# A change to a kernel

A Trainium2 kernel in raw Bass. Each change is traced through the code before it is run; then its result is given, and at the end why.

## The inputs

From the reference program:

~~~python
D_MODEL = 1024
BATCH = 1
SEQ = 256
DEPTH = 2
N_A = DEPTH // 2
N_B = DEPTH - N_A
CONV_W = 3
N_HEADS = 8
HEAD_DIM = D_MODEL // N_HEADS
BLOCK = 256
TOPK = 3
Q_CHUNK = 32
ROT_DIM = HEAD_DIM // 4
ROPE_THETA = 500000.0
MEM_LEN = 256
MEM_HEADS = 4
MEM_HEAD_DIM = D_MODEL // MEM_HEADS
D_FF = ((8 * D_MODEL + 3 * 256 - 1) // (3 * 256)) * 256
EPS = 1e-6
DEPTH_2 = 1
DN_HEADS = 8
DN_HEAD_DIM = 128
DN_WIDTH = DN_HEADS * DN_HEAD_DIM
CONV_K = 5
CHUNK = 64
MLA_HEADS = 8
Q_LORA = 512
KV_LORA = 256
NOPE_DIM = 128
ROPE_DIM = 64
V_DIM = 128
QK_DIM = NOPE_DIM + ROPE_DIM
MLA_WIDTH = MLA_HEADS * V_DIM
ROPE_THETA_2 = 10000.0
Q_BLOCK = 128
N_EXPERTS = 16
CAPACITY_FACTOR = 2
D_EXPERT = 1024
N_BRANCHES = 2
N_MOD = 6
IN_SPLITS = (3 * DN_WIDTH,
             DN_WIDTH,
             2 * DN_HEADS,
             2 * DN_HEADS,
             Q_LORA,
             KV_LORA,
             ROPE_DIM,
             N_BRANCHES * D_MODEL)
N_IN = sum(IN_SPLITS)
def setup_inputs(seed=0):
    out = dict(first_inputs(seed))
    for name, value in second_inputs(seed + 1).items():
        if name != "x":
            out[name + "_2"] = value
    return out
def setup_inputs(seed=0):
    import zlib
    import numpy as np
    out = dict(_drawn_inputs(seed))
    spreads = {}
    factors = {'norm_mem': 8.0,
     'norm_memkv': 8.0,
     'norm_ffn': 3.278,
     'norm_final': 2.714,
     'kv_norm': 8.0,
     'b_mod_2': 4.165,
     'g_mix_2': 5.612,
     'a_log_2': 2.745,
     'dn_o_gain_2': 8.0,
     'q_gain_2': 8.0,
     'w_uq_2': 3.131,
     'kv_gain_2': 8.0,
     'g_ffn_2': 5.005}
    for name, (base, spread) in spreads.items():
        noise = np.random.default_rng([zlib.crc32(name.encode()), seed]).standard_normal(out[name].shape)
        drawn = base * np.exp(spread * noise) if base else spread * noise
        out[name] = __import__('jax').numpy.asarray(drawn.astype(out[name].dtype))
    for name, factor in factors.items():
        out[name] = (out[name] * factor).astype(out[name].dtype)
    return out
~~~

## The kernel

This version passes the check below. Parts that the changes do not touch are left out, as marked.

~~~python
import math
import concourse.bass as bass
import numpy as np
from concourse import mybir
ALU = mybir.AluOpType
ACT = mybir.ActivationFunctionType
F32 = mybir.dt.float32
F32R = mybir.dt.float32r
I32 = mybir.dt.int32
AX_X = mybir.AxisListType.X
P = 128
EPS = 1e-6
# ... lines 13 to 16 left out
BANK = 512
SEQ = 256
D = 1024
KT = D // P
TT = SEQ // P
D_FF = 2816
FT = D_FF // P
ROT = 32
# ... lines 25 to 31 left out
N_EXP = 16
CAP = 2 * SEQ // N_EXP
# ... lines 34 to 38 left out
class Queue:
# ... lines 40 to 42 left out
    def do(self, fn, *after):
        self.n += 1
        def run(e):
            for sem, value in after:
                e.wait_ge(sem, value)
            fn(e).then_inc(self.sem, 1)
        self.ops.append(run)
        return (self.sem, self.n)
    def raw(self, fn):
        self.ops.append(fn)
# ... lines 53 to 59 left out
    def link_but_one(self, ins, last=False):
# ... lines 61 to 64 left out
def build(nc, A, out):
    sbuf_at = {}
    top = [0]
    def place(name, shape, dt, offset=None):
        size = 4 * int(np.prod(shape[1:]))
        if offset is None:
            offset = top[0]
            top[0] += (size + 31) // 32 * 32
        sbuf_at[name] = offset
        return nc.alloc_sbuf_tensor_at(name, list(shape), dt, offset=BASE + offset)
    BASE = (nc.sbuf_base + 63) // 64 * 64
    S = {n: nc.alloc_semaphore(n) for n in (
# ... lines 77 to 79 left out
    raw_in = [nc.alloc_semaphore(f"raw_in{s}") for s in range(RING)]
# ... lines 81 to 85 left out
    bank = [nc.alloc_psum_tensor(f"bank{b}", [P, BANK], F32) for b in range(8)]
    G = bank[:4]
    X = bank[4:]
    raw = [place(f"w_raw{s}", [P, CHUNK_W], F32) for s in range(RING)]
    whi = [place(f"w_hi{s}", [P, CHUNK_W], F32R) for s in range(RING)]
    wlo = [place(f"w_lo{s}", [P, CHUNK_W], F32R, offset=sbuf_at[f"w_raw{s}"]) for s in range(RING)]
    side = [place(f"w_mod{s}", [P, 2, D], F32) for s in range(RING)]
    ident = place("ident", [P, P], F32)
# ... lines 94 to 96 left out
    neg_half = place("neg_half", [P, 4], F32)
# ... lines 98 to 100 left out
    rope1 = place("rope1", [ROT, 2, SEQ], F32)
# ... lines 102 to 105 left out
    xn = place("xn", [P, TT, D], F32)
# ... lines 107 to 120 left out
        return (S["act_evac"], st.evac_a)
    def dve_evacs():
        return (S["dve_evac"], st.evac_v)
    bank_free = [[] for _ in range(4)]
    def finish(rows_done):
        stored = nc.alloc_semaphore("stored")
# ... lines 127 to 133 stand in the diff
            e.wait_ge(stored, 16 * TT)
        sp.raw(store)
        with nc.Block() as block:
            for engine, queue in ((block.tensor, pe), (block.scalar, act), (block.vector, dve),
                                  (block.gpsimd, pool), (block.sync, sp)):
                def run(e, queue=queue):
                    for op in queue.ops:
                        op(e)
                engine(run)
# ... lines 143 to 155 left out
        (dst, src), = parts
# ... lines 157 to 161 left out
    def load_chunks(n, source, base, beside=None):
        def run(e):
            def one(c, u):
                slot = (base + u) % RING
                m = base + c
                e.wait_ge(S["chunk_used"], m + 1)
                for dst, src in halves(source(c, raw[slot])):
                    e.dma_start(dst, src).then_inc(raw_in[slot], 16)
                if beside and c in beside:
                    beside[c](e)
            if beside:
                for c in range(n):
                    one(c, c % RING)
            else:
                loop(e, n, one)
        sp.raw(run)
    def hi_split(e, m, slot):
# ... lines 179 to 181 left out
        e.activation(whi[slot][:, 0:w], raw[slot][:, 0:w], ACT.Copy).then_inc(S["hi_ready"], 1)
# ... lines 183 to 191 left out
    def gemm(n, source, pe_chunk, act_chunk=None, dve_chunk=None, ready=(), act_ready=(),
# ... lines 193 to 203 left out
        free = [list(bank_free[(b0 + c) % RING]) for c in range(RING)]
        for c in range(max(0, n - RING), n):
            bank_free[(b0 + c) % RING] = [(evac, e0 + c + 1)]
# ... lines 207 to 231 left out
        def runner(split, chunk, waits, sem, evbase, links, chain):
            def run(e):
                def one(c, u):
                    splits(e, c, u, split)
                    if chunk is not None:
                        if isinstance(c, int) and c == 0:
                            for s_, v_ in waits:
                                e.wait_ge(s_, v_)
                        e.wait_ge(S["chunk_used"], RING + base + c + 1)
                        ch = Chain(e, chain[0], chain[1] + c * links)
                        chunk(e, c, (u + b0) % RING, ch).then_inc(sem, 1)
                        assert ch.k == links, (ch.k, links)
                if chunk is not None and n >= 2 * RING:
                    for s_, v_ in waits:
                        e.wait_ge(s_, v_)
                loop(e, n, one)
            return run
# ... lines 249 to 259 left out
    def chunk_in_parts(source, parts, bk=None, act_chunk=None, dve_chunk=None, act_ready=(), dve_ready=(), dve_links=0, by_dve=False):
        base, ea, ev, slot = st.n, st.evac_a, st.evac_v, st.n % RING
        bk = st.bank if bk is None else bk
# ... lines 263 to 267 left out
        free = list(bank_free[bk])
        bank_free[bk] = [(S["dve_evac"], ev + 1) if by_dve else (S["act_evac"], ea + 1)]
# ... lines 270 to 314 left out
    def fm_chunk(bh, bl, width=256, kts=KT):
        def chunk(e, c, u, slot):
            for f in range(width // P):
                dst = G[u][:, f * SEQ:(f + 1) * SEQ]
                for k in range(kts):
                    if f == 0:
                        wait_tile(e, k)
                    lo, hi_ = k * width + f * P, k * width + (f + 1) * P
                    e.matmul(dst, whi[slot][:, lo:hi_], bh[:, k, :], start=(k == 0), stop=False)
                    e.matmul(dst, whi[slot][:, lo:hi_], bl[:, k, :], start=False, stop=False)
                    ins = e.matmul(dst, wlo[slot][:, lo:hi_], bh[:, k, :], start=False,
                                   stop=(k == kts - 1))
            return ins
        return chunk
    def tm_chunk(bh, bl, width=256, kts=KT):
        def chunk(e, c, u, slot):
            for t in range(TT):
                dst = G[u][:, t * width:(t + 1) * width]
                for k in range(kts):
                    if t == 0:
                        wait_tile(e, k)
                    xs = slice(t * P, (t + 1) * P)
                    w0, w1 = whi[slot][:, k * width:(k + 1) * width], wlo[slot][:, k * width:(k + 1) * width]
                    e.matmul(dst, bh[:, k, xs], w0, start=(k == 0), stop=False)
                    e.matmul(dst, bh[:, k, xs], w1, start=False, stop=False)
                    ins = e.matmul(dst, bl[:, k, xs], w0, start=False, stop=(k == kts - 1))
            return ins
# ... lines 342 to 366 left out
    def copy_tm(dst, width=256, first=0):
# ... lines 368 to 370 left out
    def add_tm(dst, width=256):
        def chunk(e, c, u, ch):
            d = dst[:, :, bass.ds(c * width, width)]
            return e.tensor_tensor(d, d, G[u][:, :].rearrange("p (t n) -> p t n", t=TT), ALU.add)
# ... lines 375 to 379 left out
    for n_, k_ in VROWS:
# ... lines 381 to 387 left out
    misc = nc.alloc_semaphore("vectors_in")
    mix_in = nc.alloc_semaphore("first_gain_in")
    x_in = nc.alloc_semaphore("x_in")
    pos_in = nc.alloc_semaphore("positions_in")
# ... lines 392 to 399 left out
    def load_vectors(e):
        for n_, k_ in VROWS[1:]:
# ... lines 402 to 410 left out
        for j, nm in enumerate(("positions", "positions_2")):
            e.dma_start(pos_i[:, j, :], A[nm].broadcast_to((ROPE_2, SEQ))).then_inc(pos_in, 16)
    MISC = (misc, 16 * (len(VROWS) + 4))
    t_ones = pool.do(lambda e: e.memset(ones[:, :], 1.0))
    t_nh = pool.do(lambda e: e.memset(neg_half[:, :], -0.5))
# ... lines 416 to 422 left out
    for sw, n_ in ((swap1, ROT), (swap2, ROPE_2)):
# ... lines 424 to 430 left out
    for n_ in range(4):
        dve.raw(lambda e, n_=n_: e.memset(small[:, 164 + n_:165 + n_], 0.0).then_inc(S["chunk_used"], 1))
    act.do(lambda e: e.activation(small[:, 160:161], neg_half[:, 0:1], ACT.Square), t_nh)
    for n_ in range(4):
        dve.raw(lambda e, n_=n_: e.memset(small[:, 179 + n_:180 + n_], 0.0).then_inc(S["act_evac"], 1))
        dve.raw(lambda e, n_=n_: e.memset(small[:, 168 + n_:169 + n_], 0.0).then_inc(S["dve_evac"], 1))
        dve.raw(lambda e, n_=n_: e.memset(small[:, 172 + n_:173 + n_], 0.0).then_inc(S["lo_ready"], 1))
# ... lines 438 to 441 left out
    def rstd_rows(src, ready, width, half=None, by_act=False):
# ... lines 443 to 448 left out
        b_ = act.do(lambda e: e.activation(xn[:, 1, 0:width], src[:, 1, :], ACT.Square,
                                           accum_out=ss[:, 1:2]), *(half or ready))
# ... lines 451 to 479 left out
    def split_features(toks, gain, bias, free, also=(), into=None, behind=None, whole=None):
# ... lines 481 to 513 left out
    def norm_to_features(src, ready, gain, bias, free, vector=None, whole=None):
# ... lines 515 to 518 left out
        return split_features(turn_rows(xn, rows), gain, bias, free, whole=whole)
    def attention(heads, kts, scale, score, v, pbuf, ptbuf, ready, causal=None, free=(), vector=None, beside=None):
# ... lines 521 to 530 left out
        def softmax(h, ts):
# ... lines 532 to 546 left out
            for t_ in range(TT):
                te = act.do(lambda e, t_=t_: e.activation(
                    p3[:, t_, :], src[:, t_, :], ACT.Exp, bias=nb[:, t_:t_ + 1], scale=scale,
                    accum_out=den[:, t_:t_ + 1]), t, *wfree)
# ... lines 551 to 633 left out
    mod_used = nc.alloc_semaphore("mod_used")
    side_in = [nc.alloc_semaphore(f"mod_in{s}") for s in range(RING)]
# ... lines 636 to 639 left out
        n_ = MOD_ORDER.index(v_)
# ... lines 641 to 647 left out
        n_ = MOD_ORDER.index(v_)
        free = list(bank_free[3]) + [t_cw] if j == 0 else []
# ... lines 650 to 668 left out
    mem_in = nc.alloc_semaphore("mem_in")
# ... lines 670 to 672 left out
    for t_ in range(TT):
# ... lines 674 to 714 left out
    for j, dst in enumerate((bpair[:, 0:8], bpair[:, 8:16], xgain)):
        dve.do(lambda e, j=j, dst=dst: e.tensor_copy(dst.rearrange("p (c h) -> p c h", h=2), by_pair[:, j, :, :]))
# ... lines 717 to 751 left out
    for j, (tab, n_) in enumerate(((rope1, ROT), (rope2, ROPE_2))):
# ... lines 753 to 774 left out
    def ffn(l, prepare=None, between=None, after_bank=None):
# ... lines 776 to 781 left out
        ta = act_evacs()
# ... lines 783 to 801 left out
        for b in DOWN_BANKS:
            t_, hf = b // 2, b % 2
# ... lines 804 to 812 left out
    down_bank = nc.alloc_semaphore("down_bank")
    down_n = {"n": 0}
    def down(n, source, beside, held):
        n0 = down_n["n"]
        down_n["n"] += 4
        free = [list(w) for w in bank_free]
        all_gated = dve_evacs()
        def chunk(e, c, u, slot):
            if c == 1:
                e.wait_ge(*all_gated)
            last = c == n - 1
            for kb in ([(kk, b) for b in DOWN_BANKS for kk in range(2)] if last else
                       [(kk, b) for kk in range(2) for b in DOWN_BANKS]):
                kk, b = kb
                if c == 0 and kk == 0:
                    for w in free[b]:
                        e.wait_ge(*w)
                k = 2 * c + kk
                for t_ in (b // 2,):
                    for hf in (b % 2,):
                        dst = G[2 * t_ + hf][:, :]
                        w0 = whi[slot][:, kk * D + hf * BANK:kk * D + (hf + 1) * BANK]
                        w1 = wlo[slot][:, kk * D + hf * BANK:kk * D + (hf + 1) * BANK]
                        xh, xl = a_hi[:, k, t_ * P:(t_ + 1) * P], a_lo[:, k, t_ * P:(t_ + 1) * P]
                        e.matmul(dst, xh, w0, start=(k == 0), stop=False)
                        e.matmul(dst, xh, w1, start=False, stop=False)
                        ins = e.matmul(dst, xl, w0, start=False, stop=(k == 2 * n - 1))
                if last and kk == 1 and b != DOWN_BANKS[-1]:
                    ins.then_inc(down_bank, 1)
            return ins
# ... lines 843 to 846 left out
    def gemm_straight(n, source, chunk, beside, held=0):
        base = st.n
        load_chunks(n, source, base, beside)
        def run_pe(e):
            for c in range(n):
                e.wait_ge(S["hi_ready"], base + c + 1)
                e.wait_ge(S["lo_ready"], RING + base + c + 1)
                chunk(e, c, c % RING, (base + c) % RING).then_inc(S["chunk_used"], 1)
        pe.raw(run_pe)
        def ahead(split, n):
            def run(e):
                loop(e, n, lambda c, u: split(e, base + c + AHEAD, (base + u + AHEAD) % RING))
# ... lines 859 to 882 left out
    tx, tx1, _ = ffn(0)
# ... lines 884 to 910 left out
    gt = place("gt", [P, 2, D], F32, offset=F0)
# ... lines 912 to 918 left out
    gt_in, gfin_in = nc.alloc_semaphore("gt_in"), nc.alloc_semaphore("gfin_in")
    def load_late(e):
        for w in mem_done:
            e.wait_ge(*w)
        for j, v_ in enumerate((2, 5)):
            e.dma_start(gtb[:, j, :], A["b_mod_2"][:, v_ * D:(v_ + 1) * D].broadcast_to((P, D))).then_inc(gt_in, 16)
        e.dma_start(gfin[:, :], A["norm_final"].rearrange("(a d) -> a d", a=1).broadcast_to((P, D))).then_inc(gfin_in, 16)
        for j, nm in enumerate(("a_log_2", "dt_bias_2")):
            e.dma_start(dtb[:, j, :], A[nm].rearrange("a b c -> a (b c)").broadcast_to((P, 16))).then_inc(gfin_in, 16)
    act.raw(load_late)
    def modulation_prepare():
        after = [all_used(), dve_evacs()]
# ... lines 931 to 999 left out
    dve.raw(lambda e, m=st.n + AHEAD - 1: lo_split(e, m, m % RING))
    for t_ in range(TT):
# ... lines 1002 to 1052 left out
    conv_silu = nc.alloc_semaphore("conv_silu")
    class Conv:
# ... lines 1055 to 1067 left out
        def chunk(self, c, in_parts=False):
            if c == 0:
                for b in range(2):
                    for o_ in (0, SEQ + 2):
                        self.tz = dve.do(lambda e, b=b, o_=o_: e.memset(pad[:, b, :, o_:o_ + 2], 0.0), *self.free)
            self.padded[c] = (S["act_evac"], st.evac_a + 1)
            self.turned[c] = (S["dve_evac"], st.evac_v + 1)
            if c:
                Conv.silus += 1
                self.silu[c - 1] = (conv_silu, Conv.silus)
            def act_pad(e, c_, u, ch):
                if c:
                    self.silu_of(e, c - 1)
                if c >= 2:
                    e.wait_ge(*self.turned[c - 2])
                return e.activation(pad[:, c % 2, :, 2:2 + SEQ], G[u][:, :].rearrange("p (k t) -> p k t", k=2), ACT.Copy)
            def dve_conv(e, c_, u, ch):
                e.wait_ge(*self.padded[c])
                if c >= 2:
                    e.wait_ge(*self.silu[c - 2])
                for w in range(CONV2):
                    for f in range(2):
                        k = (c // 2) * 8 + self.h0 + (c % 2) * 2 + f
                        y = cy[:, c % 2, f, :]
                        src = pad[:, c % 2, f, w:w + SEQ]
                        ins = (e.tensor_scalar(y, src, w5col(w, k), None, ALU.mult) if w == 0 else
                               e.scalar_tensor_tensor(out=y, in0=src, scalar=w5col(w, k), in1=y, op0=ALU.mult, op1=ALU.add))
                        if (w, f) != (CONV2 - 1, 1):
                            ch.link_but_one(ins, last=(w == CONV2 - 1))
                return ins
            if in_parts:
                return chunk_in_parts(self.source(c), [fm_part(h_hi, h_lo, f) for f in range(2)], act_chunk=act_pad,
                                      dve_chunk=dve_conv, dve_links=9, dve_ready=[self.tz])
            gemm(1, self.source(c), fm_chunk(h_hi, h_lo), act_chunk=act_pad, dve_chunk=dve_conv, dve_links=9, banks_of="act",
                 act_ready=[self.tz, *self.free] if c == 0 else [], dve_ready=[self.tz])
# ... lines 1103 to 1113 left out
        dst = slot[:, 0:KT * 96].rearrange("p (k n) -> p k n", k=KT)
# ... lines 1115 to 1121 left out
        for t_ in range(TT):
# ... lines 1123 to 1135 left out
    for j, (k0, k1) in enumerate(((0, 4), (4, 6))):
# ... lines 1137 to 1143 left out
        for k in range(k0, k1):
            g_ = col("q_gain_2", k) if j == 0 else col("kv_gain_2", k - 4)
# ... lines 1146 to 1182 left out
        for t_ in range(TT):
# ... lines 1184 to 1216 left out
        cs = slice(64 * b, 64 * b + 64)
        pool.do(lambda e, b=b, cs=cs: e.memset(blk[cs, cs], 1.0), t)
        pool.do(lambda e, b=b, cs=cs: e.memset(hal[cs, b, :], 1.0), t)
        t2 = pool.do(lambda e, b=b, cs=cs: e.memset(tri[cs, :, cs], 1.0), t)
        pool.do(lambda e, cs=cs: e.affine_select(out=id64[cs, :], in_=id64[cs, :], compare_op=ALU.not_equal,
                                                 fill=1.0, base=0, pattern=[[-1, CH]], channel_multiplier=1), t2)
        pool.do(lambda e, cs=cs: e.affine_select(out=tri[cs, 0, cs], in_=tri[cs, 0, cs], compare_op=ALU.is_ge,
                                                 fill=0.0, base=0, pattern=[[1, CH]], channel_multiplier=-1), t2)
        pool.do(lambda e, cs=cs: e.affine_select(out=tri[cs, 1, cs], in_=tri[cs, 1, cs], compare_op=ALU.is_ge,
                                                 fill=0.0, base=0, pattern=[[-1, CH]], channel_multiplier=1), t2)
# ... lines 1227 to 1273 left out
        bk = G[st.bank]
        w = [t1, t_masks, *bank_free[st.bank]]
        for t_ in range(TT):
# ... lines 1277 to 1288 left out
        bank_free[st.bank] = [t2, t3]
# ... lines 1290 to 1294 left out
        for kind, g_ in enumerate((be, eg)):
# ... lines 1296 to 1309 left out
    class Group:
# ... lines 1311 to 1389 left out
        def masks(self, bk, bfree, *free):
# ... lines 1391 to 1393 left out
            for n_, other in enumerate((kf, qf)):
                w = [self.t_unit, *bfree[n_]]
                for t_ in range(TT):
                    for h in range(4):
                        for b in range(2):
                            cs = slice(t_ * P + 64 * b, t_ * P + 64 * b + 64)
                            o_ = t_ * 256 + h * 64
# ... lines 1401 to 1408 left out
            for t_ in range(TT):
# ... lines 1410 to 1415 left out
                t_T = dve.do(lambda e, t_=t_: e.tensor_tensor(f4(Tm, t_), idb, f4(Tm, t_), ALU.subtract), t2)
# ... lines 1417 to 1427 left out
        def inverse(self, bk, bfree, turn_bank, hooks, scaled_free, *free):
# ... lines 1429 to 1470 left out
            def scaled_keys(turned, t_):
                from_, store, b, tp = turned[t_]
# ... lines 1473 to 1480 left out
            def scaled_values(turned, t_):
                from_, store, b, tp = turned[t_]
# ... lines 1483 to 1513 left out
        def recur(self, bk, bfree, *free):
# ... lines 1515 to 1519 left out
            t_s, t_out, t_k, t_o = [t_T], [t_T, *free], None, None
            t_in = [t for b in range(3) for t in bfree[b]]
            o_done = []
            for step in range(4):
                way = [(d_, *place_of(d_, step)) for d_ in range(2)]
                dst = early[:, step, :, :] if step < 2 else o_late[step - 2][:, :, :]
                if step:
# ... lines 1527 to 1538 left out
                    if step < 3:
                        for d_, t_, b, cs, tok_ in way:
                            for h in range(4):
                                g_ = t_ * 16 + d_ * 8 + h0 + h
                                t_dec = act.do(lambda e, d_=d_, h=h, b=b, g_=g_: e.activation(
                                    Sst[:, d_ * 4 + h, :], Sst[:, d_ * 4 + h, :], ACT.Copy, scale=glb[:, b, g_:g_ + 1]), tk, tq)
                    t_k = dve.do(lambda e, step=step: e.tensor_tensor(rr[:, :, :], w3(0), bc4(steps[:, 0, step, h0:h0 + 4]), ALU.mult),
                                 tk, t_T, gate_t["steps"], *free)
                    t_r = dve.do(lambda e, step=step: e.tensor_tensor(rr[:, :, :], vb[:, step, :, :], rr[:, :, :], ALU.subtract), t_k, t_vb)
                    t_o = dve.do(lambda e, dst=dst, step=step: e.tensor_tensor(dst, w3(1), bc4(steps[:, 1, step, h0:h0 + 4]), ALU.mult),
# ... lines 1549 to 1553 left out
                for h in range(4):
                    for d_, t_, b, cs, tok_ in way:
                        r_ = rr[cs, h, :] if step else vb[cs, 0, h, :]
                        tv = pe.do(lambda e, h=h, cs=cs, d_=d_, t_=t_, r_=r_: e.matmul(
# ... lines 1558 to 1603 left out
    def z_part(c, bk=None, pieces=2):
# ... lines 1605 to 1623 left out
        for _ in z_part(0):
# ... lines 1625 to 1631 left out
    def sig_tm(dst, func, first=0):
# ... lines 1633 to 1642 left out
    def mla_out(c):
        def chunk(e, c_, u, ch):
            cs = slice(c * 256, (c + 1) * 256)
            return e.tensor_tensor(merged[:, :, cs], G[u][:, :].rearrange("p (t n) -> p t n", t=TT), gat[:, :, cs], ALU.mult)
# ... lines 1647 to 1665 left out
    for _ in first_side:
# ... lines 1667 to 1695 left out
        free = [group[0].t_T, group[0].t_vb, group[0].t_ks]
# ... lines 1697 to 1723 left out
    class OutNorm:
# ... lines 1725 to 1737 left out
        def lengths(self, by_act):
            sq_ = osq[self.grp]
            t = dve.do(lambda e: e.tensor_reduce(self.r0.rearrange("p (t h) -> p t h", t=TT), sq_[:, :, :, :], AX_X, ALU.add), self.t)
            t = dve.do(lambda e: e.tensor_scalar(self.r0, self.r0, 1.0 / P, EPS, ALU.mult, ALU.add), t)
# ... lines 1742 to 1744 left out
            else:
                self.tr = pool.do(lambda e: e.tensor_tensor(self.r1, self.r0, neg_half[:, 0:1].broadcast_to((P, 8)), ALU.pow),
                                  t, t_nh, pool_last())
        def scaled(self):
            rv = self.r1.rearrange("p (t h a) -> p t h a", t=TT, a=1)
            self.ts = {}
            for c in range(2):
                hs = slice(2 * c, 2 * c + 2)
                for t_ in range(TT):
                    self.ts[c] = dve.do(lambda e, hs=hs, t_=t_: e.tensor_tensor(
                        self.o[:, t_, hs, :], self.o[:, t_, hs, :], rv[:, t_, hs, :].broadcast_to((P, 2, P)), ALU.mult), self.tr, self.tz)
        def features(self, j, bk, *free):
            for kk in range(2):
                for t_ in range(TT):
                    tp = pe.do(lambda e, kk=kk, t_=t_: e.transpose(
                        bk[:, kk * SEQ + t_ * P:kk * SEQ + (t_ + 1) * P],
                        self.o[:, t_, 2 * j + kk, :], ident[:, :]), self.ts[j], *free)
# ... lines 1762 to 1766 left out
            th = act.do(lambda e: e.activation(hi, x3, ACT.Copy, scale=gain), tp)
# ... lines 1768 to 1772 left out
    def first_norm():
# ... lines 1774 to 1782 left out
        for j in range(2):
            b = st.bank
            st.bank = (b + 1) % RING
            bank_free[b] = [onorm[0].features(j, G[b], *bank_free[b])]
# ... lines 1787 to 1791 left out
    t_o = group[1].done
    onorm[1].squares(*t_o)
# ... lines 1794 to 1798 left out
    def dn_part(e, dst, slot, ks):
        for t in range(TT):
            xs = slice(t * P, (t + 1) * P)
# ... lines 1802 to 1819 left out
    dn_free = [list(bank_free[(st.bank + c) % RING]) for c in range(2)]
# ... lines 1821 to 1825 left out
    def merge(c):
        def chunk(e, c_, u, ch):
            if c:
                e.wait_ge(S["dve_evac"], ev_m + c)
            cs = slice(c * 256, (c + 1) * 256)
            ch.link(e.tensor_tensor(mt[:, c % 2, :, :], G[u][:, :].rearrange("p (t n) -> p t n", t=TT), ga[:, :, cs], ALU.mult))
            return e.tensor_tensor(merged[:, :, cs], merged[:, :, cs], mt[:, c % 2, :, :], ALU.add)
        return chunk
    def turn_columns(src, c, bk, *w):
        for kk in range(2):
            for t_ in range(TT):
                tp = pe.do(lambda e, kk=kk, t_=t_: e.transpose(
                    bk[:, kk * SEQ + t_ * P:kk * SEQ + (t_ + 1) * P],
                    src[:, t_, (2 * c + kk) * P:(2 * c + kk + 1) * P], ident[:, :]), *w)
# ... lines 1840 to 1842 left out
    def merged_features(c, t_in):
        tp = turn_columns(merged, c, X[c], t_in, xfree[c])
        x3 = X[c][:, :].rearrange("p (k t) -> p k t", k=2)
        dsl = slice(2 * c, 2 * c + 2)
        th = act.do(lambda e: e.activation(h_hi[:, dsl, :], x3, ACT.Copy), tp)
# ... lines 1848 to 1860 left out
    E, C = N_EXP, CAP
    NSLOT = 18
    first = st.n + 4
    ring_at = [sbuf_at[f"{n_}{(first + i) % RING}"] for i in range(RING) for n_ in ("w_raw", "w_hi")]
    wexp = [place(f"w_exp{i}", [P, 2, D], F32, offset=at)
            for i, at in enumerate((F0 + 24576, F0 + 32768, A0 + 16384, A0 + 24576, A0 + 32768, S0, S0 + 24576,
                                    S0 + 8192, S0 + 16384, *ring_at, XN))]
    e_in = [nc.alloc_semaphore(f"expert_in{s_}") for s_ in range(NSLOT)]
    def order():
        for x_ in range(E):
            for j in range(4):
                yield "w_gate_2", x_, j
            for j in range(4):
                yield "w_up_2", x_, j
            if x_:
                for j in range(4):
                    yield "w_down_2", x_ - 1, j
        for j in range(4):
            yield "w_down_2", E - 1, j
    def load_expert(e, n_):
        name, x_, j = list(order())[n_]
        e.dma_start(wexp[n_ % NSLOT][:, :, :],
                    A[name][0][x_][256 * j:256 * j + 256, :].rearrange("(p k) n -> p k n", k=2)).then_inc(e_in[n_ % NSLOT], 16)
# ... lines 1884 to 1886 left out
    rw_in = nc.alloc_semaphore("router_in")
    def early_experts(e):
        for w in t_o:
            e.wait_ge(*w)
        e.dma_start(rw[:, :, :], A["w_router_2"][0].rearrange("(k p) n -> p k n", p=P)).then_inc(rw_in, 16)
        for n_ in range(3):
            load_expert(e, n_)
    sp.raw(early_experts)
    def next_experts(c):
        def run(e):
            if c == 2:
                e.wait_ge(*t_gated)
            for n_ in ((3, 4), (5,), (6,))[c]:
                load_expert(e, n_)
        return {0: run} if c < 3 else None
    cE, m8, sm, iot = small[:, 64:80], small[0:E, 80:88], small[:, 88:96].rearrange("p (a t) -> p a t", a=4), small[:, 96:128]
    by_k = lambda v_: mcol[:, v_, :].rearrange("p (k a) -> p k a", a=1).broadcast_to((P, KT, E))
    xr = place("xr", [P, KT, SEQ], F32, offset=A0)
    jx = place("jx", [P, TT, D], F32, offset=A0 + 8192)
    cur = place("cur", [E, 2, SEQ], F32, offset=A0 + 40960)
    mk_ = place("mk_", [E, SEQ], F32, offset=A0 + 43008)
    zr = place("zr", [E, SEQ], F32, offset=A0 + 44032)
    t_z0r = pool.do(lambda e: e.memset(zr[:, :], 0.0), *t_o, pool_last())
    t_i = pool.do(lambda e: e.iota(iot, pattern=[[1, C]], base=1, channel_multiplier=0,
                                   allow_small_or_imprecise_dtypes=True), t_z0r)
    t = pool.do(lambda e: e.tensor_tensor(rwg[:, :, :], rw[:, :, :], by_k(2), ALU.mult), (rw_in, 16), *t_o, t_i)
    t_b = dve.do(lambda e: e.tensor_reduce(aff[:, 0, 0, :], rwg[:, :, :].rearrange("p k n -> p n k"), AX_X, ALU.add), t)
    t_rw = pool.do(lambda e: e.tensor_tensor(rwg[:, :, :], rw[:, :, :], by_k(3), ALU.mult), t_b)
    tp = pe.do(lambda e: e.matmul(X[0][:, 0:E], ones[:, :], aff[:, 0, 0, :], start=True, stop=True), t_b, xfree[0])
    t_cE = dve.do(lambda e: e.tensor_copy(cE, X[0][:, 0:E]), tp)
    xfree[0] = t_cE
    act.do(lambda e: e.activation(small[:, 177:178], neg_half[:, 0:1], ACT.Exp))
    def residual(c):
        def chunk(e, c_, u, ch):
            if c:
                e.wait_ge(S["dve_evac"], ev_r + c)
            cs = slice(c * 256, (c + 1) * 256)
            ch.link(e.tensor_tensor(mt[:, c % 2, :, :], G[u][:, :].rearrange("p (t n) -> p t n", t=TT),
                                    gt[:, 0:1, cs].broadcast_to((P, TT, 256)), ALU.mult))
            return e.tensor_tensor(x[:, :, cs], x[:, :, cs], mt[:, c % 2, :, :], ALU.add)
        return chunk
# ... lines 1928 to 1930 left out
    def row_squares(c, t_in):
        for t_ in range(TT):
            cs = slice(c * 256, (c + 1) * 256)
            if c < 3:
                t_sq.append(act.do(lambda e, t_=t_: e.activation(jx[:, t_, cs], x[:, t_, cs], ACT.Square,
                                                                 accum_out=ssq[:, t_, c:c + 1]), t_in, t_merged))
            else:
                t_sq.append(dve.do(lambda e, t_=t_: e.tensor_tensor_reduce(
                    out=jx[:, t_, cs], in0=x[:, t_, cs], in1=x[:, t_, cs], scale=1.0, scalar=0.0,
                    op0=ALU.mult, op1=ALU.add, accum_out=ssq[:, t_, c:c + 1]), t_in, t_merged))
    def raw_features(c, t_in):
        b = c % 2
# ... lines 1943 to 1948 stand in the diff
                tok = pe.do(lambda e, t_=t_, k=k: e.matmul(
                    X[2 + t_][:, 0:E], xr[:, k, t_ * P:(t_ + 1) * P], rwg[:, k, :],
                    start=(k == 0), stop=(k == KT - 1)), t_xr[c], t_rw, xfree[2 + t_])
        return tok
    for c in range(4):
# ... lines 1954 to 1957 left out
            raw_features(c - 1, (S["dve_evac"], ev_r + c))
        if c > 1:
            router_part(c - 2)
    t_x1 = dve_evacs()
    row_squares(3, t_x1)
# ... lines 1963 to 1968 stand in the diff
    t_rs = pool.do(lambda e: e.tensor_tensor(rs, rq, neg_half[:, 0:2], ALU.pow), t, t_nh, pool_last())
    xeT = place("xeT", [P, KT, E * C], F32, offset=F0 + 8192)
    ye = place("ye", [P, E // 4, D], F32, offset=sbuf_at["h_hi"])
    Sa = place("Sa", [P, TT, E * C], F32R, offset=A0)
    SG = place("SG", [P, TT, E * C], F32, offset=A0 + 4096)
    GT = place("GT", [P, E // 4, SEQ], F32, offset=A0 + 8192)
    sg = [place(f"sg{j}", [P, KT * C], F32, offset=A0 + 12288 + 1024 * j) for j in range(2)]
    hx = [place(f"hx{j}", [P, KT * C], F32, offset=A0 + 14336 + 1024 * j) for j in range(2)]
    hT = [place(f"hT{j}", [P, 2, P], F32, offset=F0 + 41024 + 1024 * j) for j in range(2)]
    cap_free = [all_used(), t_x1]
    x_hi, x_lo = (buf[:, :, :].rearrange("p k t -> p (k t)").rearrange("p (t d) -> p t d", t=TT) for buf in (h_hi, h_lo))
    def rows_hi(t_):
        act.do(lambda e: e.activation(x_hi[:, t_, :], x[:, t_, :], ACT.Copy, scale=rs[:, t_:t_ + 1]), t_rs, all_used())
    def rows_lo(t_):
        tn = act.do(lambda e: e.activation(xn[:, t_, :], x[:, t_, :], ACT.Copy, scale=rs[:, t_:t_ + 1]), t_rs)
        return pool.do(lambda e: e.tensor_tensor(x_lo[:, t_, :], xn[:, t_, :], x_hi[:, t_, :].bitcast(F32), ALU.subtract), tn)
    rows_hi(0)
    t_rows = {}
    l3 = lambda t_: X[2 + t_][:, 0:E]
    col3 = lambda v_: v_.rearrange("p (t a) -> p t a", a=1).broadcast_to((P, TT, E))
    a0, a1 = aff[:, 0, :, :], aff[:, 1, :, :]
    for t_ in range(TT):
# ... lines 1991 to 1996 left out
    t_rows[0] = rows_lo(0)
    rows_hi(1)
    t_rows[1] = rows_lo(1)
    t = dve.do(lambda e: e.tensor_reduce(sm[:, 1, :], a0, AX_X, ALU.add), t)
    t = dve.do(lambda e: e.reciprocal(sm[:, 2, :], sm[:, 1, :]), t)
# ... lines 2002 to 2007 stand in the diff
        a_, b_ = r_ % 2, (r_ + 1) % 2
        t = dve.do(lambda e, a_=a_: e.max(m8, cur[:, a_, :]), t)
        t = dve.do(lambda e, a_=a_, b_=b_: e.match_replace(cur[:, b_, :], m8, cur[:, a_, :], -1.0), t)
    ps = cur[:, 1, :]
    t = dve.do(lambda e: e.tensor_scalar(mk_[:, :], cur[:, 0, :], 0.0, None, ALU.is_lt), t)
    t = dve.do(lambda e: e.tensor_tensor_scan(ps, mk_[:, :], zr[:, :], 0.0, ALU.add, ALU.add), t, t_z0r)
# ... lines 2014 to 2019 stand in the diff
    t_S = {}
    for t_ in range(TT):
        t_S[t_] = dve.do(lambda e, t_=t_: e.tensor_tensor(
            e4(Sa, t_), iot.rearrange("p (a c) -> p a c", a=1).broadcast_to((P, E, C)),
            a1[:, t_, :].rearrange("p (e a) -> p e a", a=1).broadcast_to((P, E, C)), ALU.is_equal), t, t_i, *cap_free)
# ... lines 2025 to 2031 stand in the diff
            tp = pe.do(lambda e, b=b, k=k, t_=t_, part=part, n_=n_: e.matmul(
                G[b][:, :], part[:, t_, (k // 2) * 256:(k // 2 + 1) * 256].rearrange("p (q h) -> p h q", h=2)[:, k % 2, :], Sa[:, t_, :],
                start=(n_ == 0), stop=(n_ == 3)), t_S[t_], t_rows[t_], *bank_free[b])
# ... lines 2035 to 2048 stand in the diff
        for n_ in range(7, NCH):
            if n_ == 7:
                e.wait_ge(*t_merged)
            elif 9 <= n_ < 17:
                e.wait_ge(S["chunk_used"], RING + first - 4 + (n_ - 9) // 2 + 1)
            elif n_ == 17:
                e.wait_ge(*t_rows[1])
            elif n_ >= NSLOT:
# ... lines 2057 to 2090 stand in the diff
                e.wait_ge(e_hT, x_)
            else:
                e.wait_ge(e_gates, 2)
            for c in range(2):
# ... lines 2095 to 2100 stand in the diff
                    ins = e.transpose((XD, XT)[g_ // 2][:, o_:o_ + P], SG[:, t_, g_ * P:(g_ + 1) * P], ident[:, :])
            ins.then_inc(e_gates, 1)
        def residual_in():
            for t_ in range(TT):
# ... lines 2105 to 2113 stand in the diff
            gate_up(x_)
            if x_ == 0:
                turn_gates()
            else:
                down(x_ - 1)
            turn_hidden(x_)
# ... lines 2120 to 2123 left out
        down(E - 1)
        group_out(E // 4 - 1)
    pe.raw(pe_experts)
    gf2 = place("gf2b", [P, D], F32, offset=A0)
    g2_in = nc.alloc_semaphore("g_final_in")
    def load_g2(e):
        for w in done_before:
            e.wait_ge(*w)
        e.dma_start(gf2[:, :], A["g_final_2"].rearrange("(a d) -> a d", a=1).broadcast_to((P, D))).then_inc(g2_in, 16)
    act.raw(load_g2)
    def act_experts(e):
        for w in done_before:
            e.wait_ge(*w)
        def silu(x_):
            e.wait_ge(*used("w_up_2", x_, 3))
            if x_ >= 2:
                e.wait_ge(e_hid, x_ - 1)
            e.activation(sg[x_ % 2][:, :], XG[x_ % 2][:, 0:W4], ACT.Silu).then_inc(e_silu, 1)
        def hidden_T(x_):
            e.wait_ge(e_turned, x_ + 1)
            if x_ >= 2:
                e.wait_ge(*used("w_down_2", x_ - 2, 3))
            e.activation(hT[x_ % 2][:, :, :], XT[:, 0:W4].rearrange("p (c q) -> p c q", c=2), ACT.Copy).then_inc(e_hT, 1)
        for x_ in range(E):
            silu(x_)
            if x_ == 0:
                e.wait_ge(e_gates, 1)
                for b in range(2):
                    ins = e.activation(GT[:, 2 * b:2 * b + 2, :], (XD, XT)[b][:, :].rearrange("p (g t) -> p g t", g=2), ACT.Copy)
                ins.then_inc(e_gates, 1)
            hidden_T(x_)
    act.raw(act_experts)
    def dve_experts(e):
        for w in done_before:
            e.wait_ge(*w)
        def hidden(x_):
            e.wait_ge(e_silu, x_ + 1)
            if x_ >= 2:
                e.wait_ge(e_turned, x_ - 1)
# ... lines 2163 to 2172 stand in the diff
                y(x_ - 1)
        y(E - 1)
# ... lines 2175 to 2199 stand in the diff
    f1 = np.float32(THETA_1) ** (-np.arange(0, ROT, 2, dtype=np.float32) / np.float32(ROT))
    f2 = np.float32(THETA_2) ** (-np.arange(ROPE_2 // 2, dtype=np.float32) / np.float32(ROPE_2 // 2))
    inv[:, 0] = np.tile(f1, 4)
    inv[:, 1] = np.tile(f2, 2)
    return {"inv_freq": inv}
def kernel(**inputs):
# ... lines 2206 to 2209 left out
    for name, value in list(inputs.items()) + list(constants().items()):
# ... lines 2211 to 2217 left out
~~~

## The check

Each version is built for the chip and then run in the instruction-level simulator with its race detector on. The run must end, and the outputs must be finite and agree with the reference within bounds. A version can fail by a data race, a semaphore race, a deadlock, NaN or inf, wrong values, a read of memory that it has not written, or a refusal by the build. The simulator fills memory that was never written with NaN and refuses most reads of bytes that still belong to an earlier tile.

## Change 1, to the kernel above

~~~diff
--- before.py
+++ after.py
@@ -127,7 +127,8 @@
         waits = [all_used(), dve_evacs(), act_evacs(), (S["pool_done"], pool.n)]
         def store(e):
             for t_ in range(TT):
-                e.wait_ge(*rows_done[t_])
+                for w in rows_done[t_]:
+                    e.wait_ge(*w)
                 e.dma_start(out[0][t_ * P:(t_ + 1) * P, :], x[:, t_, :]).then_inc(stored, 16)
             for w in waits:
                 e.wait_ge(*w)
@@ -1943,6 +1944,18 @@
         tp = turn_columns(x, c, X[b], t_in, xfree[b])
         t_xr[c] = xfree[b] = act.do(lambda e: e.activation(
             xr[:, 2 * c:2 * c + 2, :], X[b][:, :].rearrange("p (k t) -> p k t", k=2), ACT.Copy), tp, t_merged)
+    warm = place("warm", [P, 384], F32R, offset=sbuf_at["rope1"])
+    t_warm = act.do(lambda e: e.activation(warm[:, :].rearrange("p (a j) -> p a j", a=3),
+                                           ident[:, :].rearrange("p (a j) -> p a j", a=1).broadcast_to((P, 3, P)), ACT.Copy), *t_o)
+    def unread(e, bk, n):
+        for _ in range(n):
+            e.matmul(bk[:, 0:384], warm[:, 0:P], warm[:, :], start=True, stop=True)
+    def unread_in_G(n, *free):
+        def run(e):
+            for w in (t_warm, *free, *bank_free[3]):
+                e.wait_ge(*w)
+            unread(e, G[3], n)
+        pe.raw(run)
     def router_part(c):
         for t_ in range(TT):
             for k in (2 * c, 2 * c + 1):
@@ -1963,6 +1976,8 @@
     raw_features(3, t_x1)
     router_part(2)
     t_log = router_part(3)
+    bank_free[3] = list(bank_free[3])
+    unread_in_G(5)
     rs, rq = small[:, 136:138], small[:, 138:140]
     t = dve.do(lambda e: e.tensor_reduce(rq, ssq, AX_X, ALU.add), *t_sq)
     t = dve.do(lambda e: e.tensor_scalar(rq, rq, 1.0 / D, EPS, ALU.mult, ALU.add), t)
@@ -2002,6 +2017,7 @@
     t_aff = dve.do(lambda e: e.tensor_tensor(a0, a0, col3(sm[:, 2, :]), ALU.mult), t)
     for t_ in range(TT):
         tp = pe.do(lambda e, t_=t_: e.transpose(X[1][0:E, t_ * P:(t_ + 1) * P], a0[:, t_, :], ident[:, :]), t_aff, xfree[1])
+    unread_in_G(17)
     t = dve.do(lambda e: e.tensor_copy(cur[:, 0, :], X[1][0:E, 0:SEQ]), tp, *cap_free)
     xfree[1] = t
     for r_ in range(C // 8):
@@ -2014,6 +2030,7 @@
     t = dve.do(lambda e: e.tensor_tensor(ps, ps, mk_[:, :], ALU.mult), t)
     for t_ in range(TT):
         tp = pe.do(lambda e, t_=t_: e.transpose(X[0][:, t_ * E:(t_ + 1) * E], ps[:, t_ * P:(t_ + 1) * P], ident[0:E, 0:E]), t, xfree[0])
+    unread_in_G(3)
     t = dve.do(lambda e: e.tensor_copy(a1, X[0][:, 0:TT * E].rearrange("p (t n) -> p t n", t=TT)), tp)
     xfree[0] = t
     e4 = lambda buf, t_: buf[:, t_, :].rearrange("p (e c) -> p e c", e=E)
@@ -2025,7 +2042,27 @@
     for t_ in range(TT):
         t_SG = dve.do(lambda e, t_=t_: e.tensor_tensor(
             e4(SG, t_), e4(Sa, t_).bitcast(F32), a0[:, t_, :].rearrange("p (e a) -> p e a", a=1).broadcast_to((P, E, C)), ALU.mult), t_S[t_])
+    e_used, e_silu, e_hid, e_turned, e_hT, e_yev, e_gates, e_out = (nc.alloc_semaphore(n_) for n_ in (
+        "expert_chunk_used", "expert_silu", "expert_hidden", "expert_turned", "expert_hidden_T",
+        "expert_y_dve", "gates_turned", "expert_group_out"))
+    XG, XD, XT = X[0:2], X[2], X[3]
+    chunk_at = {key: n_ for n_, key in enumerate(order())}
+    W4 = D // 4
+    def expert_chunk(e, name, x_, j, dst, lhs):
+        n_ = chunk_at[name, x_, j]
+        e.wait_ge(e_in[n_ % NSLOT], 16 * (n_ // NSLOT + 1))
+        for kk in range(2):
+            for c in range(4):
+                ins = e.matmul(dst[32 * c:32 * c + 32, :], lhs(2 * j + kk),
+                               wexp[n_ % NSLOT][:, kk, c * W4:(c + 1) * W4],
+                               start=(j == 0 and kk == 0), stop=(j == 3 and kk == 1))
+        ins.then_inc(e_used, 1)
     xe_at = {}
+    def first_gate(j):
+        def run(e):
+            e.wait_ge(*xe_at[2 * j + 1])
+            expert_chunk(e, "w_gate_2", 0, j, XG[0][:, 0:W4], lambda k: xeT[:, k, 0:C])
+        pe.raw(run)
     for k in range(KT):
         b = k % 4
         for n_, (t_, part) in enumerate((t_, part) for t_ in range(TT) for part in (x_hi, x_lo)):
@@ -2035,14 +2072,12 @@
         xe_at[k] = act.do(lambda e, b=b, k=k: e.activation(xeT[:, k, :], G[b][:, :], ACT.Identity,
                                                            bias=xbias[:, k:k + 1], scale=xgain[:, k:k + 1]), tp, *cap_free)
         bank_free[b] = [xe_at[k]]
+        if k in (2, 4, 6):
+            first_gate(k // 2 - 1)
+    first_gate(3)
     done_before = [(S["pe_done"], pe.n), (S["act_done"], act.n), (S["dve_done"], dve.n), act_evacs(), dve_evacs()]
     act.do(lambda e: e.activation(small[:, 178:179], neg_half[:, 0:1], ACT.Silu))
     NCH = 12 * E
-    e_used, e_silu, e_hid, e_turned, e_hT, e_yev, e_gates, e_out = (nc.alloc_semaphore(n_) for n_ in (
-        "expert_chunk_used", "expert_silu", "expert_hidden", "expert_turned", "expert_hidden_T",
-        "expert_y_dve", "gates_turned", "expert_group_out"))
-    XG, XD, XT = X[0:2], X[2], X[3]
-    chunk_at = {key: n_ for n_, key in enumerate(order())}
     def used(name, x_, j):
         return (e_used, chunk_at[name, x_, j] + 1)
     def sp_experts(e):
@@ -2057,34 +2092,31 @@
                 e.wait_ge(e_used, n_ - NSLOT + 1)
             load_expert(e, n_)
     sp.raw(sp_experts)
-    W4 = D // 4
     def pe_experts(e):
-        e.wait_ge(*t_SG)
-        def chunk(name, x_, j, dst, lhs):
-            n_ = chunk_at[name, x_, j]
-            if n_ < 4:
-                e.wait_ge(*xe_at[2 * j + 1])
-            e.wait_ge(e_in[n_ % NSLOT], 16 * (n_ // NSLOT + 1))
-            for kk in range(2):
-                for c in range(4):
-                    ins = e.matmul(dst[32 * c:32 * c + 32, :], lhs(2 * j + kk),
-                                   wexp[n_ % NSLOT][:, kk, c * W4:(c + 1) * W4],
-                                   start=(j == 0 and kk == 0), stop=(j == 3 and kk == 1))
-            ins.then_inc(e_used, 1)
         def gate_up(x_):
             if x_ >= 2:
                 e.wait_ge(e_hid, x_ - 1)
             for name, o_ in (("w_gate_2", 0), ("w_up_2", W4)):
                 for j in range(4):
-                    chunk(name, x_, j, XG[x_ % 2][:, o_:o_ + W4], lambda k: xeT[:, k, x_ * C:(x_ + 1) * C])
+                    if x_ == 0 and o_ == 0:
+                        continue
+                    expert_chunk(e, name, x_, j, XG[x_ % 2][:, o_:o_ + W4], lambda k: xeT[:, k, x_ * C:(x_ + 1) * C])
+                    if x_ == E - 1:
+                        unread(e, XG[E % 2], 4)
         def down(x_):
             e.wait_ge(e_hT, x_ + 1)
-            if x_:
+            if x_ == E - 1:
+                into = XG[E % 2]
+            elif x_:
                 e.wait_ge(e_yev, x_)
+                into = XD
             else:
                 e.wait_ge(e_gates, 2)
+                into = XD
             for j in range(4):
-                chunk("w_down_2", x_, j, XD[:, 0:W4], lambda k: hT[x_ % 2][:, k % 2, (k // 2) * C:(k // 2 + 1) * C])
+                expert_chunk(e, "w_down_2", x_, j, into[:, 0:W4], lambda k: hT[x_ % 2][:, k % 2, (k // 2) * C:(k // 2 + 1) * C])
+                if x_ == E - 1:
+                    unread(e, XT, (0, 2, 5, 6)[j])
         def turn_hidden(x_):
             e.wait_ge(e_hid, x_ + 1)
             if x_:
@@ -2095,6 +2127,7 @@
                 ins = e.transpose(XT[:, c * P:(c + 1) * P], hx[x_ % 2][:, :].rearrange("p (q h) -> p h q", h=2)[:, c, :], ident[:, :])
             ins.then_inc(e_turned, 1)
         def turn_gates():
+            e.wait_ge(*t_SG)
             for g_ in range(E // 4):
                 for t_ in range(TT):
                     o_ = (g_ % 2) * SEQ + t_ * P
@@ -2105,9 +2138,9 @@
                 for hf in range(2):
                     e.matmul(G[2 * t_ + hf][:, :], ident[:, :], x[:, t_, hf * BANK:(hf + 1) * BANK], start=True, stop=False)
         def group_out(g_):
-            e.wait_ge(e_yev, 4 * g_ + 4)
-            for t_ in range(TT):
-                for hf in range(2):
+            for hf in range(2):
+                e.wait_ge(e_yev, 4 * g_ + 4 + (hf if g_ == E // 4 - 1 else 0))
+                for t_ in range(TT):
                     e.matmul(G[2 * t_ + hf][:, :], GT[:, g_, t_ * P:(t_ + 1) * P], ye[:, g_, hf * BANK:(hf + 1) * BANK],
                              start=False, stop=(g_ == E // 4 - 1)).then_inc(e_out, 1)
         for x_ in range(E):
@@ -2163,10 +2196,12 @@
             e.tensor_tensor(hx[x_ % 2][:, :], sg[x_ % 2][:, :], XG[x_ % 2][:, W4:2 * W4], ALU.mult).then_inc(e_hid, 1)
         def y(x_):
             e.wait_ge(*used("w_down_2", x_, 3))
+            from_ = XG[E % 2] if x_ == E - 1 else XD
             for c in range(4):
                 ins = e.tensor_tensor(ye[32 * (x_ % 4):32 * (x_ % 4) + 32, x_ // 4, c * W4:(c + 1) * W4],
-                                      XD[32 * c:32 * c + 32, 0:W4], gt[32 * c:32 * c + 32, 1, c * W4:(c + 1) * W4], ALU.mult)
-            ins.then_inc(e_yev, 1)
+                                      from_[32 * c:32 * c + 32, 0:W4], gt[32 * c:32 * c + 32, 1, c * W4:(c + 1) * W4], ALU.mult)
+                if c == 3 or (c == 1 and x_ == E - 1):
+                    ins.then_inc(e_yev, 1)
         for x_ in range(E):
             hidden(x_)
             if x_:
@@ -2175,25 +2210,26 @@
     dve.raw(dve_experts)
     outs = E // 4 * 4
     msq, rstd = small[:, 128:132], small[:, 136:138]
+    inv_rms, gained_rows, squared = {}, {}, {}
+    for n_, (hf, t_) in enumerate((hf, t_) for hf in range(2) for t_ in range(TT)):
+        cs = slice(hf * BANK, (hf + 1) * BANK)
+        summed = (e_out, outs - 4 + n_ + 1)
+        squared[t_] = act.do(lambda e, t_=t_, hf=hf, cs=cs: e.activation(
+            xn[:, t_, cs], G[2 * t_ + hf][:, :], ACT.Square, scale=D ** -0.5, accum_out=msq[:, 2 * t_ + hf:2 * t_ + hf + 1]), summed)
+        gained_rows[t_, hf] = dve.do(lambda e, t_=t_, hf=hf, cs=cs: e.tensor_tensor(
+            x[:, t_, cs], G[2 * t_ + hf][:, :], gf2[:, cs], ALU.mult), summed, (g2_in, 16))
+        if hf:
+            t = dve.do(lambda e, t_=t_: e.scalar_tensor_tensor(
+                out=rstd[:, t_:t_ + 1], in0=msq[:, 2 * t_:2 * t_ + 1], scalar=EPS, in1=msq[:, 2 * t_ + 1:2 * t_ + 2],
+                op0=ALU.add, op1=ALU.add), squared[t_])
+            inv_rms[t_] = pool.do(lambda e, t_=t_: e.tensor_tensor(rstd[:, t_:t_ + 1], rstd[:, t_:t_ + 1], neg_half[:, 0:1], ALU.pow), t, t_nh)
     rows_done = []
     for t_ in range(TT):
-        for hf in range(2):
-            cs = slice(hf * BANK, (hf + 1) * BANK)
-            t = act.do(lambda e, t_=t_, hf=hf, cs=cs: e.activation(
-                xn[:, t_, cs], G[2 * t_ + hf][:, :], ACT.Square, scale=D ** -0.5, accum_out=msq[:, 2 * t_ + hf:2 * t_ + hf + 1]),
-                (e_out, outs - 4 + 2 * t_ + hf + 1))
-        t = dve.do(lambda e, t_=t_: e.scalar_tensor_tensor(
-            out=rstd[:, t_:t_ + 1], in0=msq[:, 2 * t_:2 * t_ + 1], scalar=EPS, in1=msq[:, 2 * t_ + 1:2 * t_ + 2],
-            op0=ALU.add, op1=ALU.add), t)
-        t = pool.do(lambda e, t_=t_: e.tensor_tensor(rstd[:, t_:t_ + 1], rstd[:, t_:t_ + 1], neg_half[:, 0:1], ALU.pow), t, t_nh)
-        rows_done.append(t)
-    for t_ in range(TT):
-        for hf in range(2):
-            cs = slice(hf * BANK, (hf + 1) * BANK)
-            t = dve.do(lambda e, t_=t_, hf=hf, cs=cs: e.scalar_tensor_tensor(
-                out=x[:, t_, cs], in0=G[2 * t_ + hf][:, :], scalar=rstd[:, t_:t_ + 1], in1=gf2[:, cs],
-                op0=ALU.mult, op1=ALU.mult), rows_done[t_], (g2_in, 16))
-        rows_done[t_] = t
+        ta = act.do(lambda e, t_=t_: e.activation(x[:, t_, 0:BANK], x[:, t_, 0:BANK], ACT.Copy, scale=rstd[:, t_:t_ + 1]),
+                    inv_rms[t_], gained_rows[t_, 0])
+        tv = dve.do(lambda e, t_=t_: e.tensor_scalar(x[:, t_, BANK:2 * BANK], x[:, t_, BANK:2 * BANK], rstd[:, t_:t_ + 1], None, ALU.mult),
+                    inv_rms[t_], gained_rows[t_, 1])
+        rows_done.append([ta, tv])
     return finish(rows_done)
 def constants():
     inv = np.zeros((ROPE_2, 2), np.float32)
~~~

### Trace

1. The diff, hunk by hunk.
   - `finish`: `store` waits on every entry of `rows_done[t_]`, now a list.
   - New `warm` [P, 384] F32R at the offset of `rope1`, an ACT copy of `ident` into it, `unread` (matmuls into 384 columns of a bank), and `unread_in_G` (raw PE op, bank G[3], waits on `t_warm`, `free`, `bank_free[3]`).
   - `unread_in_G(5)` after `router_part(3)`, with `bank_free[3] = list(bank_free[3])` before it; `unread_in_G(17)` after the affinity transposes; `unread_in_G(3)` after the position transposes.
   - The expert semaphores, `XG`, `XD`, `XT`, `chunk_at` and `W4` move up; `expert_chunk` and `first_gate` are new. `first_gate` is queued at k = 2, 4, 6 and after the loop.
   - `pe_experts`: the `t_SG` wait moves to `turn_gates`; expert 0's gate is skipped; `unread` runs into XG[0] and XT at the last expert; `down(15)` goes to XG[0].
   - `group_out` runs hf outermost, and the last group waits `e_yev` at 16 and then 17. `y(15)` increments twice.
   - The tail norm is reordered: square and gain per bank, then scaling of x halves on ACT and DVE.

2. `warm`: 384 x 4 = 1536 bytes. `rope1` is [32, 2, 256] F32 with 4 x 512 = 2048 bytes per partition, reserved on all partitions, so it fits. The writer is `t_warm`, an ACT copy with an F32R output after `*t_o`; every use waits on `t_warm` or follows such a use on PE. The output view is 3 x 128 and the input is `ident` repeated three times, matching. The readers of `rope1` are left out. A matmul of 384 fp32 columns stays inside one 2 KiB bank.

3. `unread_in_G`. When is its wait list formed? The function body only defines `run` and calls `pe.raw(run)`. `raw` is `self.ops.append(fn)`, so nothing in `run` executes at that point. The ops are called in `finish`: `for op in queue.ops: op(e)` inside `nc.Block()`, and `finish` is reached only at `return finish(rows_done)`, after all of `build`. So `*bank_free[3]` is looked up after every later assignment to that entry. `free` is bound at the call and is empty in all three calls.

4. What does `bank_free[3]` hold then? The assignment `bank_free[3] = list(bank_free[3])` makes a fresh list at trace time but does not freeze anything for the closure, which indexes the outer list again. After it, the xeT loop runs `b = k % 4` and `bank_free[b] = [xe_at[k]]`: at k = 3 the entry becomes [xe_at[3]], at k = 7 it becomes [xe_at[7]]. No printed line after that assigns it. A later assignment in left-out lines could only name a still later event. Other places in the code copy at trace time, as in `free = list(bank_free[bk])` and `*bank_free[b]` passed as arguments to `pe.do`, which are evaluated at the call.

5. Does that wait ever pass? `xe_at[7]` is an `act.do` ticket, (ACT semaphore, n), where n counts ACT increments through the k = 7 activation. That activation waits `tp`, the last of the four PE matmuls for k = 7, with `start=(n_ == 0), stop=(n_ == 3)`. Those matmuls are queued on PE after all three `unread_in_G` ops. The first of these, `unread_in_G(5)`, sits after `router_part(3)`. PE emits `e.wait_ge(*t_warm)` and then `e.wait_ge` on the k = 7 ACT count. The PE stream takes its waits in program order, so the k = 7 matmuls are never reached, ACT never issues its k = 7 evacuation, and the count stays short.

   Could the ACT semaphore reach n otherwise? Each `do` adds exactly 1 and `n` is the number of `do` calls on that queue, so n requires that activation itself or later ones on the same in-order queue, which stand behind it. The cycle closes: PE waits on ACT, ACT waits on PE.

6. Do earlier steps let PE through some other way? The reordering the Trainium skill gives PE is only the pull-ahead of LDWEIGHTS before in-flight matmuls; matmuls start in program order, and the semaphore wait sits in PE's instruction stream. No path round the wait exists. The hang arises on every schedule.

7. `first_gate`, for comparison, also reads late: `xe_at[2 * j + 1]`. It indexes by a fixed key, never overwritten: j = 0, 1, 2, 3 give xe_at[1], [3], [5], [7]. It is queued after the matmuls for k = 2, 4, 6 and after k = 7, so each awaited ACT op depends only on PE work in front. `expert_chunk` uses e_in[0..3] at 16, loaded by `early_experts` and `next_experts`. X[0] was last read by the DVE copy to `a1`, and the preceding xeT matmuls wait on `t_S`, which follows that copy. This part closes.

8. Last expert. `gate_up(15)` writes XG[1] and `unread` hits XG[0]; the reader `hidden(14)` is covered by `turn_hidden(14)` with `e.wait_ge(e_hid, 15)`, issued earlier on PE. `down(15)` writes XG[0] after `e_hT` 16, and `unread` into XT follows the same wait, whose increment comes from the ACT read of XT. `y(15)` reads XG[0] after the last down chunk. Closes.

9. `e_yev`: y(0) to y(14) give 15; y(15) gives 16 after c = 1 and 17 after c = 3. Columns 0 to 511 of `ye` are c = 0 and 1, so hf = 0 at 16 and hf = 1 at 17 match. Groups 0 to 2 wait 4, 8, 12. `turn_gates` waits on `t_SG` before reading SG. Closes.

10. Tail. e_out 13, 14, 15, 16 map to (hf, t) = (0,0), (0,1), (1,0), (1,1), as in `group_out`'s new order. One point stays open: `squared` on ACT and `gained_rows` on DVE wait the same `summed` and read the same bank G[2 * t_ + hf] with nothing between them. The PSUM page of the Trainium skill names two engines reading one bank and quadrant at once as a collision. That would be a possible bank conflict, but it lies at the kernel's end, beyond the hang. The scalings of x wait on `inv_rms` and on their `gained_rows`, and `store` waits on both.

11. Weighing. The PSUM sharing in the tail depends on timing and is never reached. The wait in `unread_in_G` is certain: it resolves to the k = 7 evacuation while PE has yet to issue the k = 7 matmuls. The forecast is that the run stops at `unread_in_G(5)`, with PE and ACT waiting on each other.

Verdict before the run: it deadlocks (chance of passing: 3 in 100).

### Result

The version deadlocked.

~~~text
DeadlockException: Deadlock detected!
simulate(): machine quiescent with 15 timeline(s) still parked — deadlock:
  Core 0: PE waits for ACT, ACT waits for PE.
  The program has branches, so an instruction said to be still to come may never run.
  Core 0: PE is stuck at I-10547 (Matmult, kernel.py:1952): act_done (Sem101) is 378 and must be >= 386. ACT I-14699 (Activation, kernel.py:2072) would add 1, but comes 1 instruction after I-14698, where ACT is stuck; 14 more instructions would add to it.
  Core 0: ACT is stuck at I-14698 (EventSemaphore, just before kernel.py:2072): pe_done (Sem100) is 1737 and must be >= 1745. PE I-10554 (Matmult, kernel.py:2019) would add 1, but comes 6 instructions after I-10547, where PE is stuck; 35 more instructions would add to it.
  Core 0: PL is stuck at I-18269 (EventSemaphore, just before kernel.py:2225): dve_done (Sem102) is 584 and must be >= 605. DVE I-17618 (TensorCopy, kernel.py:2021) would add 1, but comes 1 instruction after I-17617, where DVE is stuck; 24 more instructions wo
~~~

## Trying a fix

Steps 3 to 5 found it: PE's 386 on `act_done` is the k = 7 evacuation, eight past 378; ACT's 1745 on `pe_done` is the k = 0 matmuls behind. The message is cut in Pool's line. `unread_in_G` must bind the list at its call, serving all three calls.

~~~diff
--- before.py
+++ after.py
@@ -1952,6 +1952,7 @@
             e.matmul(bk[:, 0:384], warm[:, 0:P], warm[:, :], start=True, stop=True)
     def unread_in_G(n, *free):
+        waits = [t_warm, *free, *bank_free[3]]
         def run(e):
-            for w in (t_warm, *free, *bank_free[3]):
+            for w in waits:
                 e.wait_ge(*w)
             unread(e, G[3], n)
~~~

All three calls precede the xeT loop, so `waits` holds only `t_warm` and the evacuation of G[3] from before that loop, and PE no longer waits on work behind it. No count or space changes. A remaining risk was hidden by the hang: the tail, where ACT and DVE read one bank of G. Steps 7 to 9 hold, so a pass is likely. Chance of passing: 85 in 100.

The patched version failed with a data race.

~~~text
PsumBankConflict: PSUM bank conflict (core 0): DVE READ(bank0) and the earlier Activation READ(bank0) both use PSUM bank 0, partitions 0-31, and nothing orders them: the earlier instruction is Activation instruction #753 and engine DVE is only synchronized with Activation instructions through #752. Two engines may not access one 2048-byte PSUM bank within the same 32-partition quadrant at the same time, reads included and whether or not their bytes overlap (here partitions 0-127 on Activation and 0-127 on DVE): the bank is one single-ported RAM per partition and the hardware does not arbitrate. On trn2 the NEFF runs to completion and NRT reports TRAINIUM_NC_ERROR_TYPE_PSUM_COLLISION (NRT_EXEC_COMPLETED_WITH_ERR, code 1004), a colliding read can return corrupted data and a colliding Activation or DVE write is mostly dropped; measured for every pairing of a PE write, an Activation read or write and a DVE read or write in one block, clean across quadrants and across banks. Order the two with a semaphore wait, or put them on different banks. (neuron-cc's scheduler fences such pairs, in a
~~~

### A second try, on top of the first

The first fault is gone: the run passes the wait in `unread_in_G`, and a second fault that the hang hid now shows, the point step 10 left open. The message, cut at its end, names reads of bank 0 by ACT and DVE, with DVE synchronized through Activation #752 and not #753. Bank 0 is G[0]. At hf = 0, t_ = 0 the added tail queues `squared[t_]` on ACT and `gained_rows[t_, hf]` on DVE; both read G[2 * t_ + hf] = G[0] after the same `summed`, and DVE's other wait, `g2_in`, orders nothing against ACT. G[2], G[1] and G[3] repeat the slip. A repair has to order each pair: `gained_rows` must also wait on `squared[t_]`, just assigned for that bank. One line serves all four, keeping the new order.

~~~diff
--- before.py
+++ after.py
@@ -2219,5 +2219,5 @@
             xn[:, t_, cs], G[2 * t_ + hf][:, :], ACT.Square, scale=D ** -0.5, accum_out=msq[:, 2 * t_ + hf:2 * t_ + hf + 1]), summed)
         gained_rows[t_, hf] = dve.do(lambda e, t_=t_, hf=hf, cs=cs: e.tensor_tensor(
-            x[:, t_, cs], G[2 * t_ + hf][:, :], gf2[:, cs], ALU.mult), summed, (g2_in, 16))
+            x[:, t_, cs], G[2 * t_ + hf][:, :], gf2[:, cs], ALU.mult), summed, squared[t_], (g2_in, 16))
         if hf:
             t = dve.do(lambda e, t_=t_: e.scalar_tensor_tensor(
~~~

Each DVE gain now follows the ACT square of its bank, and the next square reads another bank. No deadlock arises: the four squares wait only on `e_out` and precede the ACT scalings that need DVE. No count or space changes, since a wait alone is added. The printed expert phase orders its ACT and DVE reads through `e_silu` and `e_hid`. What remains is a fault at the store or wrong values. Chance of passing: 90 in 100.

The patched version passed the check.

The pass confirms both patches together; the run of the first patch already tested the binding in `unread_in_G` and ended in the bank conflict, not in a deadlock. The patched version was not run on a chip. Both faults are cured: PE awaits an event in front of it, and each shared bank gets one needed order. What is given up is ACT and DVE reading one bank of G at once, which PSUM forbids. One sentence of the second try is too wide: `g2_in` comes from a DMA that `load_g2` issues on ACT's queue after `done_before`, so it does order DVE after earlier ACT work, but not after the squares.

## Why change 1 failed

A closure queued with `raw` looks up outer names when it executes, so where the ticket of the moment of the call is meant and later code reassigns its list entry, the ticket must be bound at the call. The rule comes from the code. The printed code before the change queues no closure that reads `bank_free` at execution: `*bank_free[b]` was unpacked as an argument of `pe.do`.

The second rule is PSUM's: two engines may not access one bank and quadrant at once, two reads included. Before the change the DVE read of G waited on `rows_done[t_]`, which followed the ACT squares through the `rstd` operations; the new tail replaced that chain by the shared `summed`.

On a chip the unpatched waits could not be met either; the Trainium skill's page on debugging hangs lists unsatisfiable semaphore waits as a cause (not run).

The trace in hindsight. Steps 3 to 5 decided the first fault, and they hold. Step 4 left open whether omitted lines assign `bank_free[3]` later; the count that PE awaited settles that it is the k = 7 evacuation.

Step 10 had the second fault in view and rightly placed it beyond the hang. It called the conflict possible, and step 11 left it to timing; the run of the first patch reported it because nothing orders the two reads, and its message counts reads too.

To carry over. When a change queues a closure that runs after the whole program is traced, check whether each wait list it uses is read at the call or at execution; a list entry that later code reassigns, such as `bank_free[3]`, can then name an event behind the wait. Once a hang is mended, check the code behind it too: two engines, for example two released by one event, must not access the same PSUM bank and quadrant unordered, even if both only read.
